# A change to a kernel

A Trainium2 kernel in Tile for eight cores. Each change is traced through the code before it is run; then its result is given, and at the end why.

## The inputs

From the reference program:

~~~python
D_MODEL = 1024
BATCH = 1
SEQ = 1024
DEPTH = 1
HEAD_DIM = 64
N_HEADS_A = 8
N_KV_A = 2
GQA_GROUP = N_HEADS_A // N_KV_A
N_HEADS_B = 8
WIDTH_A = N_HEADS_A * HEAD_DIM
WIDTH_B = N_HEADS_B * HEAD_DIM
KV_WIDTH_A = N_KV_A * HEAD_DIM
IN_WIDTH = WIDTH_A + 2 * KV_WIDTH_A + 3 * WIDTH_B
D_FF = 2816
CONV_WIDTH = 3
GRID_W = 64
ROPE_THETA = 10000.0
ROPE_AXIS_DIM = HEAD_DIM // 2
Q_BLOCK = 128
DIL_BLOCK = 64
DILATED_PATTERNS = ((128, 1), (512, 4), (2048, 16))
NORM_EPS = 1e-6
NEG_INF = -1e30
kernel_name = "hybrid_gqa_axialrope_dilated_alibi_convffn"
_drawn_inputs = setup_float32
def setup_float32(seed: int = 0) -> dict:
    key = jax.random.key(0)
    ks = jax.random.split(key, 16)
    f32 = jnp.float32
    def gain(k, n):
        return 1.0 + 0.05 * jax.random.normal(k, (n,), f32)
    return {
        "x": jax.random.normal(ks[0], (BATCH, SEQ, D_MODEL), f32),
        "norm1_g": gain(ks[1], D_MODEL),
        "w_in": jax.random.normal(ks[2], (D_MODEL, IN_WIDTH), f32) * D_MODEL ** -0.5,
        "qa_norm_g": gain(ks[3], HEAD_DIM),
        "ka_norm_g": gain(ks[4], HEAD_DIM),
        "qb_norm_g": gain(ks[5], HEAD_DIM),
        "kb_norm_g": gain(ks[6], HEAD_DIM),
        "outa_norm_g": gain(ks[7], WIDTH_A),
        "outb_norm_g": gain(ks[8], WIDTH_B),
        "w_out": jax.random.normal(ks[9], (WIDTH_A + WIDTH_B, D_MODEL), f32) * (WIDTH_A + WIDTH_B) ** -0.5,
        "norm2_g": gain(ks[10], D_MODEL),
        "w_up": jax.random.normal(ks[11], (D_MODEL, 2 * D_FF), f32) * D_MODEL ** -0.5,
        "conv_w": jax.random.normal(ks[12], (CONV_WIDTH, 2 * D_FF), f32) * CONV_WIDTH ** -0.5,
        "conv_b": 0.02 * jax.random.normal(ks[13], (2 * D_FF,), f32),
        "w_down": jax.random.normal(ks[14], (D_FF, D_MODEL), f32) * D_FF ** -0.5,
    }
def setup_float32(seed=0):
    import zlib
    import numpy as np
    out = dict(_drawn_inputs(seed))
    spreads = {}
    factors = {'conv_b': 4.717}
    for name, (base, spread) in spreads.items():
        noise = np.random.default_rng([zlib.crc32(name.encode()), seed]).standard_normal(out[name].shape)
        drawn = base * np.exp(spread * noise) if base else spread * noise
        out[name] = __import__('jax').numpy.asarray(drawn.astype(out[name].dtype))
    for name, factor in factors.items():
        out[name] = (out[name] * factor).astype(out[name].dtype)
    return out
def setup_inputs():
    return {k: jnp.asarray(v).astype(jnp.bfloat16) for k, v in setup_float32(0).items()}
~~~

## The kernel

This version passes the check below.

~~~python
import contextlib
import numpy as np
import concourse.bass as bass
from concourse import mybir
BF = mybir.dt.bfloat16
F32 = mybir.dt.float32
I32 = mybir.dt.int32
A = mybir.AluOpType
AF = mybir.ActivationFunctionType
AX = mybir.AxisListType
ET = mybir.EngineType
EPS = 1e-6
NEG = -1e30
LIMIT = 0x41A00000
GRP = [list(range(8))]
def input_shard_spec():
    return {}
def _bf16(a):
    return np.ascontiguousarray(a.astype(mybir.dt.np(BF)))
def _tables():
    rows = 1024 // 64
    row = np.repeat(np.arange(rows, dtype=np.float32), 64)
    col = np.tile(np.arange(64, dtype=np.float32), rows)
    inv = (np.float32(10000.0) ** (-np.arange(0, 32, 2, dtype=np.float32) / 32)).astype(np.float32)
    ar, ac = row[:, None] * inv[None], col[:, None] * inv[None]
    cr, sr, cc, sc = np.cos(ar), np.sin(ar), np.cos(ac), np.sin(ac)
    C = np.concatenate([cr, cr, cc, cc], 1)
    S = np.concatenate([-sr, sr, -sc, sc], 1)
    cs = np.stack([C, S], 1).reshape(8, 128, 2, 64).transpose(1, 2, 0, 3)
    p = np.arange(128)[:, None]
    b = np.zeros((8, 128, 640), np.float64)
    for h in range(8):
        slope = 2.0 ** (-(h + 1))
        d = np.arange(256)[None] - 64 - p
        b[h, :, :256] = np.where(np.abs(d) <= 64, -slope * np.abs(d), NEG)
        for i in range(3):
            d = np.arange(128)[None] + 128 * (1 - i) - p
            m = (np.abs(d) <= 64).astype(np.float64) + (d % 4 == 0)
            b[h, :, 256 + 128 * i : 384 + 128 * i] = np.where(
                m > 0, -slope * 4 * np.abs(d) + np.log(np.maximum(m, 1)), NEG
            )
    return _bf16(cs), _bf16(b), _bf16(np.exp(b)), _bf16(np.eye(128))
def kernel(tc, ins, outs):
    nc = tc.nc
    V, S, G, T = nc.vector, nc.scalar, nc.gpsimd, nc.tensor
    cs_np, bias_np, exp_np, id_np = _tables()
    d_cs = nc.inline_tensor(cs_np, name="rope_tab")
    d_bias = nc.inline_tensor(bias_np, name="bias_tab")
    d_exp = nc.inline_tensor(exp_np, name="expbias_tab")
    d_id = nc.inline_tensor(id_np, name="ident_tab")
    es = contextlib.ExitStack()
    def sbp(st, name, side="left", bufs=1):
        return st.enter_context(tc.sbuf_pool(name=name, bufs=bufs, side=side, reuse_waits="tile"))
    def psp(st, name, side="left", bufs=1):
        return st.enter_context(tc.psum_pool(name=name, bufs=bufs, side=side, reuse_waits="tile"))
    with es:
        cst = sbp(es, "cst")
        wts = sbp(es, "wts")
        ident = cst.tile([128, 128], BF, name="ident")
        vecT = cst.tile([128, 4, 44], F32, name="vecT")
        taps = cst.tile([128, 11, 4, 3, 33], BF, name="taps")
        gT = cst.tile([128, 3, 8], F32, name="gT")
        blk = cst.tile([128, 128], BF, name="blk")
        onesD = cst.tile([128, 128], BF, name="onesD")
        epsc = cst.tile([128, 1], F32, name="epsc")
        send = [cst.tile([128, 8, 66 + 2 * h], BF, name=f"send{h}") for h in range(2)]
        recv = [cst.tile([128, 8, 66 + 2 * h], BF, name=f"recv{h}") for h in range(2)]
        xown = [cst.tile([128, 8, 66 + 2 * h], BF, name=f"xown{h}") for h in range(2)]
        wout = wts.tile([128, 8, 1024], BF, name="wout")
        wup = [wts.tile([128, 8, 2, 256], BF, name=f"wup{i}") for i in range(11)]
        ea = contextlib.ExitStack()
        att = sbp(ea, "att", "right")
        pap = sbp(ea, "pap", "right", 5)
        eb = contextlib.ExitStack()
        p1 = sbp(eb, "p1")
        wk = sbp(eb, "wk", bufs=2)
        vec = att.tile([44, 4, 128], BF, name="vec")
        vg = att.tile([8, 3, 128], BF, name="vg")
        gq = p1.tile([128, 4, 64], BF, name="gq")
        gr = p1.tile([1, 4, 64], BF, name="gr")
        w_sb = p1.tile([128, 8, 6, 64], BF, name="w_sb")
        tab = p1.tile([128, 2, 8, 64], BF, name="tab")
        xT = p1.tile([128, 8, 1056], BF, name="xT")
        ropeC = p1.tile([128, 8, 2, 64], BF, name="ropeC")
        ropeS = p1.tile([128, 8, 2, 64], BF, name="ropeS")
        gsw = p1.tile([128, 2, 64], BF, name="gsw")
        ebt = att.tile([128, 640], BF, name="ebt")
        bias = att.tile([128, 640], BF, name="bias")
        def loadx(t):
            nc.sync.dma_start_transpose(
                out=xT[:, :, 16 + 128 * t : 144 + 128 * t], in_=ins["x"][0, 128 * t : 128 * t + 128, :]
            )
        S.preload_act_table_set("natural_log_exp_and_others")
        pida = nc.scalar.partition_id()
        loadx(0)
        G.dma_start(out=ident[:], in_=d_id[:])
        G.dma_start(out=vg[0:8, 0, :], in_=ins["norm1_g"].rearrange("(j p) -> j p", p=128))
        pid = nc.sync.partition_id()
        pidv = nc.vector.partition_id()
        wi = ins["w_in"]
        wqb = wi[:, 768:2304].rearrange("(k p) (i c) -> p k i c", p=128, i=3)
        wkv = wi[:, 512:768].rearrange("(k p) (i c) -> p k i c", p=128, i=2)
        wqa = wi[:, 0:512].rearrange("(k p) c -> p k c", p=128)
        pidg = nc.gpsimd.partition_id()
        for n in range(12):
            kk, i = n // 6, n % 6
            ks = slice(4 * kk, 4 * kk + 4)
            q, r = (nc.sync, pid) if n in (4, 5, 8, 9) else (G, pidg) if n in (6, 7) else (S, pida)
            if i == 0:
                src = wqa[:, ks, bass.ds(r * 64, 64)]
            elif i % 2:
                src = wqb[:, ks, i // 2, bass.ds(r * 64, 64)]
            else:
                src = wkv[:, ks, i // 2 - 1, bass.ds((r // 4) * 64, 64)]
            q.dma_start(out=w_sb[:, ks, i, :], in_=src)
        for n, g in enumerate(["qa_norm_g", "qb_norm_g", "ka_norm_g", "kb_norm_g"]):
            G.dma_start(out=gr[:, n, :], in_=ins[g][:].rearrange("(o d) -> o d", o=1))
        loadx(1)
        nc.sync.dma_start(out=tab[:], in_=d_cs[:])
        for t in range(2, 8):
            loadx(t)
        nc.sync.dma_start(out=ebt[:], in_=d_exp[bass.ds(pid, 1), :, :].rearrange("o p f -> (o p) f"))
        nc.sync.dma_start(out=bias[:], in_=d_bias[bass.ds(pid, 1), :, :].rearrange("o p f -> (o p) f"))
        wo = ins["w_out"].rearrange("(two r p) n -> two p r n", two=2, p=64)
        for r in range(0, 8, 2):
            for two in range(2):
                nc.sync.dma_start(out=wout[64 * two : 64 * two + 64, r : r + 2, :], in_=wo[two, :, r : r + 2, :])
        wu = ins["w_up"].rearrange("(k p) (g n) -> g p k n", p=128, g=2)
        for i in range(11):
            for g in range(2):
                for k in range(0, 8, 2):
                    nc.sync.dma_start(
                        out=wup[i][:, k : k + 2, g, :], in_=wu[g][:, k : k + 2, 256 * i : 256 * i + 256]
                    )
        ec = contextlib.ExitStack()
        with ea:
            qTA = att.tile([128, 1024], BF, name="qTA")
            kTA = att.tile([128, 1024], BF, name="kTA")
            qTB = att.tile([128, 1024], BF, name="qTB")
            kTB = att.tile([128, 1024], BF, name="kTB")
            vv = att.tile([128, 8, 4, 64], BF, name="vv")
            vB4 = att.tile([128, 8, 128], BF, name="vB4")
            cab = att.tile([128, 2], F32, name="cab")
            cmx = att.tile([128, 1], F32, name="cmx")
            can = att.tile([128, 2], F32, name="can")
            gmx = p1.tile([128, 4], F32, name="gmx")
            gB = p1.tile([128, 64], BF, name="gB")
            gBT = att.tile([128, 1], F32, name="gBT")
            man = lambda *e: tc.manual_schedule(engines=set(e))
            two = psp(es, "two", bufs=2)
            big = psp(ea, "big", "right", 2)
            po = psp(ea, "po", "right", 1)
            def bank():
                return two.tile([128, 512], F32, name="pt", tag="pt")
            def bankb():
                return two.tile([128, 8, 128], BF, name="ptb", tag="pt")
            def pair():
                return big.tile([128, 2, 512], F32, name="ps", tag="ps")
            def small(src, rows, n):
                ps = bankb()
                for s in range(n):
                    T.transpose(ps[:, s, 0:rows], src[0:rows, s, :], ident[0:rows, 0:rows])
                return ps[:, 0:n, 0:rows]
            def warm(n):
                ps = bank()
                for _ in range(n):
                    T.matmul(ps[:, 0:128], ident[:], ident[:], start=True, stop=True)
            kr = kTB[:].rearrange("d (m r) -> d r m", r=4)
            qr = qTB[:].rearrange("d (m r) -> d r m", r=4)
            WIN = [
                [(1, 0, 0), (2, 0, 256), (0, 1, 0), (3, 1, 192), (4, 1, 384)],
                [(5, 0, 0), (6, 0, 256), (7, 1, 0), (4, 1, 192), (3, 1, 384)],
            ]
            mx = att.tile([128, 32], F32, name="mx")
            nm = att.tile([1, 2, 1024], BF, name="nm")
            one = att.tile([1, 128], BF, name="one")
            mxb = att.tile([128, 24], BF, name="mxb")
            rc = att.tile([128, 512], F32, name="rc")
            rcb = rc[:].bitcast(BF).rearrange("p (a b) -> p a b", a=2)
            def span(h, t):
                lo, hi = max(128 * t - 64, 512 * h, 0), min(128 * t + 192, 512 * h + 512)
                return lo, hi, lo - 128 * t + 64
            class Attention:
                def __init__(self, h, slow, o=None):
                    self.h, self.slow, self.o, self.P = h, slow, o or [None, None], {}
                    self.nB = 0
                    self.steps = [("a", 0), ("a", 1), ("a", 2), ("b1", 0), ("b2", 0), ("a", 3)]
                    if h:
                        self.steps = [("b1", 0), ("b2", 0), ("a", 0), ("a", 1), ("a", 2), ("a", 3)]
                def scores(self, n, weigh=True, split=False):
                    kind, i = self.steps[n]
                    h, slow, q0 = self.h, self.slow, 512 * self.h
                    ps = None if split or slow else pair()
                    if slow:
                        return self.slow_scores(n)
                    P = pap.tile([128, 2, 512], BF, name="P", tag="P")
                    self.P[n] = P
                    f = lambda ap: ap.rearrange("p a b -> p (a b)")
                    if kind == "a":
                        for u in range(2):
                            t = 2 * i + u
                            o = bank() if split else ps[:, u, :]
                            T.matmul(o[:], kTA[:, 128 * t : 128 * t + 128], qTA[:, q0 : q0 + 512], start=True, stop=True)
                            if split:
                                S.activation(P[:, u, :], o[:], AF.Exp)
                        if not split:
                            S.activation(P[:], ps[:], AF.Exp)
                    elif kind == "b1":
                        for t, bk, off in WIN[h]:
                            lo, hi, e0 = span(h, t)
                            o = ps[:, bk, off : off + hi - lo]
                            T.matmul(o, kTB[:, 128 * t : 128 * t + 128], qTB[:, lo:hi], start=True, stop=True)
                        S.activation(f(P[:])[:, 0:960], f(ps[:])[:, 0:960], AF.Exp)
                    else:
                        for r in range(4):
                            for a in range(2):
                                o = ps[:, r // 2, 256 * (r % 2) + 128 * a : 256 * (r % 2) + 128 * a + 128]
                                T.matmul(
                                    o, kr[:, r, 128 * a : 128 * a + 128], qr[:, r, 128 * h : 128 * h + 128], start=True, stop=True
                                )
                        S.activation(P[:], ps[:], AF.Exp)
                    if weigh:
                        self.weigh(n)
                def slow_scores(self, n):
                    kind, i = self.steps[n]
                    h, q0 = self.h, 512 * self.h
                    P = self.P[n] = rcb
                    nmr = nm[:, 1].rearrange("o (m r) -> o r m", r=4)
                    def part(o, k, q, m, b=None):
                        T.matmul(o, k, q, start=True, stop=False)
                        if b is not None:
                            T.matmul(o, ident[:], b, start=False, stop=False)
                        T.matmul(o, one[0:1, 0:128], m, start=False, stop=True)
                    pq = pair()
                    for u in range(2):
                        ps = pq[:, u, :]
                        if kind == "a":
                            t = 2 * i + u
                            part(ps[:], kTA[0:64, 128 * t : 128 * t + 128], qTA[0:64, q0 : q0 + 512], nm[:, 0, q0 : q0 + 512])
                            w = 512
                        elif kind == "b1":
                            w = 0
                            for t, bk, off in WIN[h]:
                                if bk == u:
                                    lo, hi, e0 = span(h, t)
                                    w = off + hi - lo
                                    part(
                                        ps[:, off:w], kTB[0:64, 128 * t : 128 * t + 128], qTB[0:64, lo:hi], nm[:, 1, lo:hi],
                                        bias[:, e0 : e0 + hi - lo],
                                    )
                        else:
                            e0 = 256 + 128 * (1 - h)
                            w = 512
                            for r in (2 * u, 2 * u + 1):
                                for a in range(2):
                                    c = 256 * (r % 2) + 128 * a
                                    part(
                                        ps[:, c : c + 128], kr[0:64, r, 128 * a : 128 * a + 128],
                                        qr[0:64, r, 128 * h : 128 * h + 128], nmr[:, r, 128 * h : 128 * h + 128],
                                        bias[:, e0 + 128 * a : e0 + 128 * a + 128],
                                    )
                        S.activation(P[:, u, 0:w], ps[:, 0:w], AF.Exp)
                def weigh(self, n):
                    kind, h = self.steps[n][0], self.h
                    if self.slow or kind == "a":
                        return
                    P = self.P[n]
                    if kind == "b1":
                        V.tensor_tensor(
                            P[:, 0].rearrange("p (a b) -> p a b", a=2),
                            P[:, 0].rearrange("p (a b) -> p a b", a=2),
                            ebt[:, 0:256].unsqueeze(1).to_broadcast([128, 2, 256]),
                            A.mult,
                        )
                        for t, bk, off in WIN[h][2:]:
                            lo, hi, e0 = span(h, t)
                            o = P[:, bk, off : off + hi - lo]
                            V.tensor_tensor(o, o, ebt[:, e0 : e0 + hi - lo], A.mult)
                    else:
                        e0 = 256 + 128 * (1 - h)
                        g = lambda ap: ap.rearrange("p b (r c) -> p (b r) c", r=2)
                        V.tensor_tensor(g(P[:]), g(P[:]), ebt[:, e0 : e0 + 256].unsqueeze(1).to_broadcast([128, 4, 256]), A.mult)
                def to_b(self, out, lhsT, rhs):
                    self.nB += 1
                    T.matmul(out, lhsT, rhs, start=(self.nB == 1), stop=(self.nB == 13), skip_group_check=True)
                def values(self, n):
                    kind, i = self.steps[n]
                    w = 0 if kind == "a" else 1
                    if self.o[w] is None:
                        self.o[w] = po.tile([128, 512], F32, name=f"o{w}", tag=f"o{w}")
                    oA, oB = self.o
                    h, q0, P = self.h, 512 * self.h, self.P.pop(n)
                    f = lambda ap: ap.rearrange("p a d -> p (a d)")
                    if kind == "a":
                        for u in range(2):
                            t = 2 * i + u
                            T.matmul(oA[:], f(vv[:, t, 0:2, :]), P[:, u, :], start=(t == 0), stop=(t == 7))
                    elif kind == "b1":
                        for t, bk, off in WIN[h]:
                            lo, hi, _e = span(h, t)
                            self.to_b(oB[:, lo - q0 : hi - q0], f(vv[:, t, 2:4, :]), P[:, bk, off : off + hi - lo])
                    else:
                        ov = oB[:].rearrange("p (m r) -> p r m", r=4)
                        for r in range(4):
                            for a in range(2):
                                c = 256 * (r % 2) + 128 * a
                                self.to_b(ov[:, r, :], vB4[:, 2 * r + a, :], P[:, r // 2, c : c + 128])
                def all(self):
                    for n in range(6):
                        self.scores(n)
                        self.values(n)
            def maxima():
                V.memset(one[:], 1.0)
                for t in range(8):
                    for u in range(2):
                        ps = bank()
                        T.matmul(
                            ps[:], qTA[0:64, 128 * t : 128 * t + 128], kTA[0:64, 512 * u : 512 * u + 512], start=True, stop=True
                        )
                        V.reduce_max(mx[:, 2 * t + u : 2 * t + u + 1], ps[:], AX.X)
                    pb = bank()
                    lo, hi = max(128 * t - 64, 0), min(128 * t + 192, 1024)
                    e0 = lo - 128 * t + 64
                    n = hi - lo
                    T.matmul(pb[:, 0:n], qTB[0:64, 128 * t : 128 * t + 128], kTB[0:64, lo:hi], start=True, stop=False)
                    T.matmul(pb[:, 0:n], ident[:], bias[:, e0 : e0 + n], start=False, stop=True)
                    V.reduce_max(mx[:, 16 + t : 17 + t], pb[:, 0:n], AX.X)
                    pb = bank()
                    r, a = t // 2, t % 2
                    for b in range(2):
                        i = 1 - (b - a)
                        o = pb[:, 128 * b : 128 * b + 128]
                        T.matmul(
                            o, qr[0:64, r, 128 * a : 128 * a + 128], kr[0:64, r, 128 * b : 128 * b + 128], start=True, stop=False
                        )
                        T.matmul(o, ident[:], bias[:, 256 + 128 * i : 384 + 128 * i], start=False, stop=True)
                    V.reduce_max(mx[:, 24 + t : 25 + t], pb[:, 0:256], AX.X)
                m2 = mx[:, 0:16].rearrange("p (t u) -> p t u", u=2)
                V.tensor_tensor(mxb[:, 0:8], m2[:, :, 0], m2[:, :, 1], A.max)
                V.tensor_copy(mxb[:, 8:24], mx[:, 16:32])
                for i in range(3):
                    for u in range(2):
                        row = bank()[0:1, :]
                        for t in range(4):
                            k = 8 * i + 4 * u + t
                            T.matmul(row[:, 128 * t : 128 * t + 128], mxb[:, k : k + 1], ident[:], start=True, stop=True)
                        if i < 2:
                            V.tensor_scalar(nm[:, i, 512 * u : 512 * u + 512], row, -1.0, None, A.mult)
                        else:
                            nv = nm[:, 1].rearrange("o (m r) -> o r m", r=4)[:, 2 * u : 2 * u + 2]
                            V.scalar_tensor_tensor(nv, row.rearrange("o (r m) -> o r m", r=2), -1.0, nv, A.mult, A.min)
            def spare():
                i = len(spares) % 2
                spares.append(po.tile([128, 512], F32, name=f"o{i}", tag=f"o{i}"))
                return spares[-1]
            spares = []
            at_ = lambda w: slice(64 * w, 64 * w + 64)
            def flat(t):
                return t[:].rearrange("p a b -> p (a b)")[:, 0:512]
            def inverse(o, E):
                num, rb = flat(x1[1]), flat(hT[1])
                for w in range(2):
                    S.activation(rc[at_(w), :], o[w][at_(1 - w), :], AF.Ln)
                for w in range(2):
                    (S.copy if E is S else E.tensor_copy)(num[at_(w)], o[w][at_(w), :])
                S.activation(rb, rc[:], AF.Exp, scale=-1.0)
            def scaled(h):
                V.tensor_tensor(
                    send[h][:, :, 2:66],
                    flat(x1[1]).rearrange("p (t c) -> p t c", c=64),
                    flat(hT[1]).rearrange("p (t c) -> p t c", c=64),
                    A.mult,
                )
            psP, qns, psTs, chain, sxs = {}, {}, {}, {}, {}
            def squares(t):
                sx = sxs[t] = wk.tile([128, 8, 128], BF, name=f"sx{t % 2}")
                xt = xT[:, :, 16 + 128 * t : 144 + 128 * t]
                if t % 2:
                    S.activation(sx[:], xt, AF.Square)
                else:
                    (G if t else V).tensor_tensor(sx[:], xt, xt, A.mult)
            def project(t, k0=0, k1=8):
                if t % 2 == 0 and k0 == 0:
                    psP[t // 2] = pair()
                ps = psP[t // 2]
                for k in range(k0, k1):
                    T.matmul(
                        ps[:, t % 2, 0:384],
                        xT[:, k, 16 + 128 * t : 144 + 128 * t],
                        w_sb[:, k].rearrange("p i c -> p (i c)"),
                        start=(k == 0),
                        stop=(k == 7),
                        skip_group_check=True,
                    )
                if k1 == 8:
                    sx = sxs.pop(t)
                    for k in range(8):
                        T.matmul(
                            ps[:, t % 2, 384:385], sx[:, k], onesD[:, 0:1], start=False, stop=(k == 7), skip_group_check=True
                        )
            def norms1(tp):
                ps = psP[tp]
                mm = wk.tile([128, 2, 5], F32, name="mm")
                e2 = wk.tile([128, 2], F32, name="e2")
                m4 = wk.tile([128, 2, 4], F32, name="m4")
                sq = wk.tile([128, 2, 256], BF, name="sq")
                r5 = wk.tile([128, 2, 5], F32, name="r5")
                S.activation(sq[:], ps[:, :, 0:256], AF.Square)
                V.tensor_scalar(mm[:, :, 4], ps[:, :, 384], EPS, None, A.add)
                V.tensor_scalar(e2[:], ps[:, :, 384], EPS, EPS * EPS, A.mult, A.add)
                V.tensor_reduce(m4[:], sq[:].rearrange("p t (h d) -> p t h d", d=64), AX.X, A.add)
                V.scalar_tensor_tensor(
                    mm[:, :, 0:4], m4[:], 1.0 / 64, e2[:].unsqueeze(2).to_broadcast([128, 2, 4]), A.mult, A.add
                )
                chain[tp] = (mm, r5)
            def norms2(tp):
                mm, r5 = chain[tp]
                S.activation(mm[:], mm[:], AF.Ln)
                S.activation(r5[:], mm[:], AF.Exp, scale=-0.5)
            def norms3(tp):
                qn = qns[tp] = wk.tile([128, 2, 2, 2, 64], BF, name="qn")
                V.tensor_tensor(
                    qn[:].rearrange("p u n a d -> p u (n a) d"),
                    psP[tp][:, :, 0:256].rearrange("p u (h d) -> p u h d", d=64),
                    chain[tp][1][:, :, 0:4].unsqueeze(3).to_broadcast([128, 2, 4, 64]),
                    A.mult,
                )
                V.tensor_tensor(
                    vv[:, 2 * tp : 2 * tp + 2, 0:4:3, :],
                    psP[tp][:, :, 256:384].rearrange("p u (h d) -> p u h d", d=64),
                    chain[tp][1][:, :, 4:5].unsqueeze(3).to_broadcast([128, 2, 2, 64]),
                    A.mult,
                )
            def norms4(tp):
                t0 = 2 * tp
                t1 = wk.tile([128, 4, 64], BF, name="t1")
                qa = qns[tp][:, :, :, 0, :].rearrange("p u n d -> p (u n) d")
                V.tensor_tensor(t1[:], qa, ropeC[:, t0 : t0 + 2].rearrange("p u n d -> p (u n) d"), A.mult)
                t2 = wk.tile([128, 4, 64], BF, name="t2")
                hv = lambda ap: ap.rearrange("p u (b h i) -> p u b h i", b=2, h=2)
                for h in range(2):
                    V.tensor_tensor(
                        hv(t2[:])[:, :, :, h, :],
                        hv(qa)[:, :, :, 1 - h, :],
                        hv(ropeS[:, t0 : t0 + 2].rearrange("p u n d -> p (u n) d"))[:, :, :, h, :],
                        A.mult,
                    )
                V.tensor_tensor(qa, t1[:], t2[:], A.add)
            def turnq(tp):
                qn = qns[tp]
                psq = po.tile([128, 512], F32, name=f"o{tp % 2}", tag=f"o{tp % 2}")[:, 0:256].bitcast(BF)
                psq = psTs["q", tp] = psq.rearrange("p (n u c) -> p n u c", n=2, u=2)
                for u in range(2):
                    for n in range(2):
                        T.transpose(psq[:, n, u, :], qn[:, u, n].rearrange("p a d -> p (a d)"), ident[:])
            def evac(tp, which, E):
                psq = psTs["q", tp]
                cs = slice(256 * tp, 256 * tp + 256)
                B = which[1] == "B"
                src = psq[64 * B : 64 * B + 64, int(which[0] == "k")].rearrange("p t c -> p (t c)")
                dst = {"kA": kTA, "kB": kTB, "qA": qTA, "qB": qTB}[which][0:64, cs]
                if which == "kB":
                    if E is S:
                        S.mul(dst, src, gBT[64:128, 0:1])
                    else:
                        E.tensor_scalar(dst, src, gBT[64:128, 0:1], None, A.mult)
                elif E is S:
                    S.copy(dst, src)
                else:
                    E.tensor_copy(dst, src)
            def bound(p):
                if p == 1:
                    V.tensor_reduce(gmx[:], gq[:], AX.X, A.max, apply_absolute_value=True)
                elif p == 2:
                    V.scalar_tensor_tensor(cab[:], gmx[:, 0:2], 64 * 1.02, gmx[:, 2:4], A.mult, A.mult)
                    V.tensor_scalar(can[:], cab[:], -1.0, None, A.mult)
                    V.tensor_reduce(cmx[:], cab[:], AX.X, A.max)
                    V.tensor_scalar(kTA[64:65, :], qTA[64:65, :], can[64:65, 0:1], None, A.mult)
                    V.tensor_scalar(kTB[64:65, :], qTB[64:65, :], can[64:65, 1:2], None, A.mult)
            def classes(a):
                pv = psTs["v", a] = bank()[:, 0:256].rearrange("p (r d) -> p r d", r=4)
                for i in range(4):
                    for r in range(4):
                        T.matmul(
                            pv[32 * i : 32 * i + 32, r, :], ident[:, r:128:4], vv[:, 4 * a + i, 3, :], start=True, stop=True,
                            tile_position=(0, 32 * i),
                        )
            def evacv(a):
                V.tensor_copy(vB4[:].rearrange("p (r a) d -> p a r d", a=2)[:, a, :, 64:128], psTs.pop(("v", a)))
            def scale_w(E, k):
                w = w_sb[:, k].rearrange("p i c -> p (i c)")
                if E is S:
                    S.mul(w, w, gT[:, 0, k : k + 1])
                else:
                    E.tensor_scalar(w, w, gT[:, 0, k : k + 1], None, A.mult)
            with man(ET.PE, ET.Activation, ET.DVE, ET.Pool):
                V.memset(onesD[:], 1.0 / 1024)
                for t, c in ((qTA, 1.0), (qTB, 1.0), (kTA, 0.0), (kTB, 0.0)):
                    V.memset(t[64:128, :], c)
                V.memset(blk[:], 0.0)
                V.memset(blk[0:64, 0:64], 1.0 / 512)
                V.memset(blk[64:128, 64:128], 1.0 / 512)
                V.memset(epsc[:], EPS)
                G.memset(vv[:, :, 1:3, :], 1.0)
                G.memset(vB4[:, :, 0:64], 1.0)
                warm(2)
                V.tensor_copy(gT[:, 0:1, :], small(vg[:, 0:1, :], 8, 1))
                warm(22)
                for k in range(4):
                    scale_w(S if k == 1 else V, k)
                project(0, 0, 4)
                warm(4)
                squares(0)
                for k in range(4, 8):
                    scale_w(S if k == 6 else V, k)
                project(0, 4, 8)
                pg = bank()
                T.matmul(pg[:, 0:256], onesD[0:1, :], gr[:].rearrange("o n d -> o (n d)"), start=True, stop=True)
                pgv = pg[:, 0:256].rearrange("p (n d) -> p n d", d=64)
                V.tensor_scalar(gq[:, 0:2, :], pgv[:, 0:2, :], 128.0, None, A.mult)
                V.tensor_scalar(gq[:, 2:4, :], pgv[:, 2:4, :], 1024.0, None, A.mult)
                V.tensor_tensor(gB[:], gq[:, 1, :], gq[:, 3, :], A.mult)
                gv = gq[:].rearrange("p (n two) d -> p n two d", two=2)[:, :, 0, :]
                sw = lambda ap: ap.rearrange("p n (b h i) -> p (n b) h i", b=2, h=2)
                for h in range(2):
                    V.tensor_copy(
                        sw(gsw[:])[:, :, h, :],
                        gq[:].rearrange("p (n two) (b h i) -> p n two b h i", two=2, b=2, h=2)[:, :, 0, :, 1 - h, :],
                    )
                squares(1)
                G.memset(xT[:, :, 14:16], 0.0)
                G.memset(xT[:, :, 1040:1042], 0.0)
                for h in range(2):
                    G.memset(send[h][:], 0.0)
                squares(2)
                project(1)
                ps = bankb()
                T.transpose(ps[0:64, 0, :], gB[:], ident[:])
                G.dma_start(out=vg[0:8, 1, :], in_=ins["norm2_g"].rearrange("(j p) -> j p", p=128))
                G.dma_start(out=vg[0:8, 2, 0:64], in_=ins["outa_norm_g"].rearrange("(j p) -> j p", p=64))
                G.dma_start(out=vg[0:8, 2, 64:128], in_=ins["outb_norm_g"].rearrange("(j p) -> j p", p=64))
                G.dma_start(out=vec[0:44, 0:3, :], in_=ins["conv_w"].rearrange("w (j p) -> j w p", p=128))
                G.dma_start(out=vec[0:44, 3, :], in_=ins["conv_b"].rearrange("(j p) -> j p", p=128))
                for n in range(2):
                    V.tensor_tensor(ropeC[:, :, n, :], tab[:, 0], gv[:, n : n + 1, :].to_broadcast([128, 8, 64]), A.mult)
                for n in range(2):
                    V.tensor_tensor(ropeS[:, :, n, :], tab[:, 1], gsw[:, n : n + 1, :].to_broadcast([128, 8, 64]), A.mult)
                V.tensor_copy(gBT[64:128, :], ps[0:64, 0, 0:1])
                def spread(w):
                    for g in range(2):
                        for j in range(2):
                            G.tensor_copy(
                                taps[:, :, 2 * g + j, w, :],
                                vecT[:, w, 22 * g + j : 22 * g + 22 : 2].unsqueeze(2).to_broadcast([128, 11, 33]),
                            )
                att0 = Attention(0, False)
                for p in range(1, 4):
                    norms1(p - 1)
                    squares(2 * p + 1)
                    if p < 3:
                        squares(2 * p + 2)
                    project(2 * p)
                    if p == 2:
                        S.copy(gT[:, 1:3, :], small(vg[:, 1:3, :], 8, 2))
                        S.copy(vecT[:], small(vec[:], 44, 4))
                        for w in range(3):
                            spread(w)
                    if p > 1:
                        turnq(p - 2)
                    if p == 3:
                        classes(0)
                    norms2(p - 1)
                    if p > 1:
                        evac(p - 2, "kA", V)
                        evac(p - 2, "qA", S)
                        evac(p - 2, "qB", S)
                        evac(p - 2, "kB", S)
                    if p == 3:
                        evacv(0)
                    norms3(p - 1)
                    if p < 3:
                        bound(p)
                    norms4(p - 1)
                    project(2 * p + 1)
                cregm = nc.values_load(
                    cmx[0:1, 0:1].bitcast(I32),
                    engines=[ET.PE, ET.DVE],
                    skip_runtime_bounds_check_because="only compared with a constant",
                )
                creg = nc.values_load(
                    cmx[0:1, 0:1].bitcast(I32),
                    engines=[ET.PE, ET.Activation, ET.DVE],
                    skip_runtime_bounds_check_because="only compared with a constant",
                )
                norms1(3)
                att0.scores(0, split=True)
                turnq(2)
                evac(2, "kA", V)
                evac(2, "kB", V)
                norms2(3)
                att0.scores(1)
                norms3(3)
                att0.scores(2, split=True)
                norms4(3)
                att0.scores(3, False)
                turnq(3)
                evac(3, "kB", V)
                evac(3, "kA", S)
                evac(2, "qA", V)
                evac(2, "qB", V)
                evac(3, "qB", V)
                evac(3, "qA", V)
                cc = ec.enter_context(tc.collective(replica_groups=GRP, shared_outs=[recv[0][:], recv[1][:]], sems=2))
                with tc.If(cregm > LIMIT, preferred_fallthrough_block=False):
                    maxima()
                att0.scores(4, False)
                att0.scores(5)
                att0.values(0)
                att0.weigh(3)
                classes(1)
                evacv(1)
                att0.values(1)
                for h in range(2):
                    V.tensor_copy(xown[h][:], xT[:, :, bass.ds(pidv * 64 + 512 * h + 14, 66 + 2 * h)])
                att0.weigh(4)
                at = Attention(1, False, [bank(), bank()])
                at.scores(0)
                att0.values(2)
                at.scores(1)
            eb.close()
            ffl = sbp(es, "ffl")
            wdn = ffl.tile([128, 22, 1024], BF, name="wdn")
            wd = ins["w_down"].rearrange("(j p) n -> p j n", p=128)
            for j in range(22):
                for c in range(2):
                    nc.sync.dma_start(out=wdn[:, j, 512 * c : 512 * c + 512], in_=wd[:, j, 512 * c : 512 * c + 512])
            NT = [64, 66]
            NW = [66, 68]
            x1 = [ffl.tile([128, 8, 66 + 2 * h], BF, name=f"x1{h}") for h in range(2)]
            hT = [ffl.tile([128, 8, 66 + 2 * h], BF, name=f"hT{h}") for h in range(2)]
            sq1 = ffl.tile([128, 8, 68], BF, name="sq1")
            xg = ffl.tile([128, 8, 68], BF, name="xg")
            mixn = ffl.tile([128, 8, 68], BF, name="mixn")
            rr = [ffl.tile([128, 68], BF, name=f"rr{i}") for i in range(2)]
            rf = ffl.tile([128, 68], F32, name="rf")
            def rstd(h, ps, out):
                W = NW[h]
                S.activation(rf[:, 0:W], ps[:, 0:W], AF.Ln, bias=epsc[:])
                S.activation(out[:, 0:W], rf[:, 0:W], AF.Exp, scale=-0.5)
            def gain(k):
                return lambda n: gT[:, k, :].unsqueeze(2).to_broadcast([128, 8, n])
            def tail1(h, parts, new=bank):
                W = NW[h]
                rv = recv[h][:, :, 0:W]
                if 0 in parts:
                    if h:
                        S.activation(sq1[:, :, 0:W], rv, AF.Square)
                    else:
                        V.tensor_tensor(sq1[:, :, 0:W], rv, rv, A.mult)
                if 1 in parts:
                    (G if h else V).tensor_tensor(xg[:, :, 0:W], rv, gain(2)(W), A.mult)
                if 2 in parts:
                    ps = new()
                    for k in range(8):
                        T.matmul(ps[:, 0:W], blk[:], sq1[:, k, 0:W], start=(k == 0), stop=(k == 7))
                    rstd(h, ps, rr[0])
                    V.tensor_tensor(mixn[:, :, 0:W], xg[:, :, 0:W], rr[0][:, 0:W].unsqueeze(1).to_broadcast([128, 8, W]), A.mult)
            def tail2(h, m0, new=bank):
                W = NW[h]
                px = new()
                pv = px[:, 0 : 4 * W].rearrange("p (m w) -> p m w", m=4)
                for i in range(4):
                    m = m0 + i
                    for k in range(8):
                        T.matmul(pv[:, i, :], wout[:, k, 128 * m : 128 * m + 128], mixn[:, k, 0:W], start=(k == 0), stop=(k == 7))
                V.tensor_tensor(x1[h][:, m0 : m0 + 4, 0:W], pv, xown[h][:, m0 : m0 + 4, 0:W], A.add)
                xv = x1[h][:, m0 : m0 + 4, 0:W]
                S.activation(sq1[:, m0 : m0 + 4, 0:W], xv, AF.Square)
                (G if h else V).tensor_tensor(
                    xg[:, m0 : m0 + 4, 0:W], xv, gT[:, 1, m0 : m0 + 4].unsqueeze(2).to_broadcast([128, 4, W]), A.mult
                )
            def tail3(h):
                W = NW[h]
                ps = bank()
                for k in range(8):
                    T.matmul(ps[:, 0:W], onesD[:], sq1[:, k, 0:W], start=(k == 0), stop=(k == 7))
                rstd(h, ps, rr[1])
                V.tensor_tensor(hT[h][:, :, 0:W], xg[:, :, 0:W], rr[1][:, 0:W].unsqueeze(1).to_broadcast([128, 8, W]), A.mult)
            def halo(h):
                s = send[h]
                V.tensor_copy(s[:, 1:8, 0:2], s[:, 0:7, 64:66])
                if h:
                    V.tensor_copy(s[:, 0, 0:2], send[0][:, 7, 64:66])
                    V.tensor_copy(s[:, 0:7, 66:68], s[:, 1:8, 2:4])
            def exchange(h):
                inc = cc.remote_dma_broadcast_einops(
                    recv[h][:], send[h][:], remote_sem=cc.sems[h], rearrange="R p S f -> S p R f"
                )
                cc.wait_inc(cc.sems[h], inc, acquire=[recv[h][:]])
            with man(ET.PE, ET.Activation, ET.DVE):
                att0.values(3)
                att0.values(5)
                att0.values(4)
                with tc.If(creg > LIMIT, preferred_fallthrough_block=False):
                    Attention(0, True, att0.o).all()
                inverse(att0.o, V)
                scaled(0)
                halo(0)
                exchange(0)
                at.scores(2)
                at.values(0)
                at.scores(3)
                at.values(1)
                at.scores(4)
                tail1(0, (0, 1))
                at.values(2)
                at.scores(5)
                at.values(3)
                at.values(4)
                tail1(0, (2,), spare)
                at.values(5)
                with tc.If(creg > LIMIT, preferred_fallthrough_block=False):
                    Attention(1, True, at.o).all()
                inverse(at.o, S)
                tail2(0, 0, spare)
                tail2(0, 4, spare)
                scaled(1)
                halo(1)
                exchange(1)
        ec.close()
        ffr = sbp(es, "ffr", "right")
        fw = sbp(es, "fw", "right", 2)
        fc = sbp(es, "fc", "right", 12)
        fg = sbp(es, "fg", "right", 4)
        act = [ffr.tile([128, 22, 64 + 2 * h], BF, name=f"act{h}") for h in range(2)]
        yT = ffr.tile([128, 8, 66], BF, name="yT")
        osb = [ffr.tile([66, 1024], BF, name=f"osb{h}") for h in range(2)]
        pu = psp(es, "pu", "right", 3)
        pd = psp(es, "pd", "right", 1)
        held = {}
        half = []
        def add2():
            if half:
                h, i, c, m = half.pop()
                b = 22 + 2 * i
                if h == 0 or i in (6, 7, 9):
                    V.tensor_tensor(c[:], c[:], m[:, :, 2, :], A.add)
                    G.tensor_tensor(
                        c[:, 2:4], c[:, 2:4], vecT[:, 3, b : b + 2].unsqueeze(2).to_broadcast([128, 2, NT[h]]), A.add
                    )
                else:
                    V.tensor_tensor(c[:, 0:2], c[:, 0:2], m[:, 0:2, 2, :], A.add)
                    for j in range(2):
                        V.scalar_tensor_tensor(
                            c[:, 2 + j], m[:, 2 + j, 2, :], vecT[:, 3, b + j : b + j + 1], c[:, 2 + j], A.add, A.add
                        )
        ups = {}
        def upmm(h, i, k0=0, k1=8):
            W = NW[h]
            if k0 == 0:
                ups[h, i] = pu.tile([128, 512], F32, name="pu", tag="pu")
            pv = ups[h, i][:, 0 : 4 * W].rearrange("p (c w) -> p c w", c=4)
            src = xg if h == 0 and i < 3 else hT[h]
            for g in range(2):
                for j in range(2):
                    for k in range(k0, k1):
                        T.matmul(
                            pv[:, 2 * g + j, :],
                            wup[i][:, k, g, 128 * j : 128 * j + 128],
                            src[:, k, 0:W],
                            start=(k == 0 and (k1 == 8 or 2 * g + j == 0)),
                            stop=(k == 7),
                            skip_group_check=True,
                        )
        def up(h, i, then=None):
            W, n = NW[h], NT[h]
            raw = h == 0 and i < 3
            if (h, i) not in ups:
                upmm(h, i)
            pv = ups.pop((h, i))[:, 0 : 4 * W].rearrange("p (c w) -> p c w", c=4)
            u = fw.tile([128, 4, W], BF, name="u", tag="u")
            if raw:
                V.tensor_tensor(u[:], pv, rr[1][:, 0:W].unsqueeze(1).to_broadcast([128, 4, W]), A.mult)
            else:
                S.copy(u[:], pv)
            if then:
                then()
            m = fw.tile([128, 4, 3, n], BF, name="m", tag="m")
            ua = u[:]
            q = n // 2
            c = fc.tile([128, 4, n], BF, name="c", tag="c")
            halves = [(0, 2), (2, 4)] if (h, i) == (1, 10) else [(0, 4)]
            for a, b in halves:
                win = bass.AP(ua.tensor, ua.offset + a * W, [ua.ap[0], [W, b - a], [1, 3], [q, 2], [1, q]])
                V.tensor_tensor(
                    m[:, a:b].rearrange("p c t (r n) -> p c t r n", r=2),
                    win,
                    taps[:, i, a:b, :, 0:q].unsqueeze(3).to_broadcast([128, b - a, 3, 2, q]),
                    A.mult,
                )
            if h == 0 or i == 0:
                add2()
            for a, b in halves:
                V.tensor_tensor(c[:, a:b], m[:, a:b, 0, :], m[:, a:b, 1, :], A.add)
            held[h, i] = c
            half.append((h, i, c, m))
            if h:
                add2()
        def glu(h, i):
            n = NT[h]
            c = held.pop((h, i))
            ge = fg.tile([128, 2, n], BF, name="ge", tag="ge")
            for j in range(2):
                b = 2 * i + j
                S.activation(ge[:, j], c[:, j], AF.Gelu_apprx_tanh, bias=vecT[:, 3, b : b + 1])
            E = V if (h, i) == (1, 10) else G
            E.tensor_tensor(act[h][:, 2 * i : 2 * i + 2, :], c[:, 2:4], ge[:], A.mult)
        d0 = pd.tile([128, 8, 64], F32, name="d0")
        d1 = [pd.tile([128, 512], F32, name=f"d1{i}") for i in range(2)]
        g1 = [(d1[0][:], 0), (d1[1][:], 4), (d0[:].rearrange("p m w -> p (m w)"), 6)]
        g1 = [g1[0]] * 4 + [g1[1]] * 2 + [g1[2]] * 2
        dv = [
            [d0[:, m, :] for m in range(8)],
            [t[:, 66 * (m - b) : 66 * (m - b) + 66] for m, (t, b) in enumerate(g1)],
        ]
        def down(h, j, m0=0, m1=8):
            for m in range(m0, m1):
                first = j == 0 and (m == 0 or (h == 1 and m in (4, 6)))
                T.matmul(
                    dv[h][m], wdn[:, j, 128 * m : 128 * m + 128], act[h][:, j, :], start=first, stop=(j == 21), skip_group_check=True
                )
        def rows(h, m0, m1):
            n = NT[h]
            if h == 0:
                src = d0[:, m0:m1, :]
            else:
                src = g1[m0][0][:, 0 : 66 * (m1 - m0)].rearrange("p (m w) -> p m w", w=66)
            V.tensor_tensor(yT[:, m0:m1, 0:n], src, x1[h][:, m0:m1, 1 : 1 + n], A.add)
        def cols(h, m0, m1):
            n = NT[h]
            ps = bankb()
            w = 128 * (m1 - m0)
            for m in range(m0, m1):
                T.transpose(ps[0:n, m - m0, :], yT[:, m, 0:n], ident[:])
            dst, src = osb[h][0:n, 128 * m0 : 128 * m1], ps[0:n].rearrange("p m c -> p (m c)")[:, 0:w]
            if h and m0:
                V.tensor_copy(dst, src)
            else:
                S.copy(dst, src)
        M = (ET.PE, ET.Activation, ET.DVE, ET.Pool)
        out = outs[0][0]
        pend = []
        def step(h, i, glus, keep=0, then=None):
            up(h, i, then)
            for _ in range(glus):
                if len(pend) > keep:
                    glu(*pend.pop(0))
            pend.append((h, i))
        with man(*M):
            upmm(0, 0, 0, 4)
            upmm(0, 1, 0, 4)
            upmm(0, 0, 4, 8)
            tail3(0)
            upmm(0, 1, 4, 8)
            upmm(0, 2)
            for i in range(11):
                if i == 9:
                    upmm(0, 9)
                    tail3(1)
                step(0, i, 0 if i < 10 else 2)
                if i == 0:
                    tail1(1, (0, 1))
                if i == 3:
                    tail1(1, (2,))
                if i in (6, 7):
                    tail2(1, 4 * (i - 6))
            for i in range(3):
                step(1, i, 2)
                if i == 2:
                    for j in range(3):
                        down(0, j)
        all0 = wout[0:64]
        all1 = [wup[c][0:66].rearrange("p k g n -> p k (g n)") for c in range(3)]
        with tc.collective(replica_groups=GRP, shared_outs=[all0] + all1, sems=5) as c2, man(*M):
            def gather(dst, src, i):
                inc = c2.remote_dma_broadcast_einops(dst, src, remote_sem=c2.sems[i], repeat="R p f -> S p R f")
                c2.wait_inc(c2.sems[i], inc, acquire=[dst])
            def half_out(c):
                cs = slice(512 * c, 512 * c + 512)
                cols(0, 4 * c, 4 * c + 4)
                dst = all0[:, :, cs]
                gather(dst, osb[0][0:64, cs], c)
                nc.sync.dma_start(out=out[63:511, cs].rearrange("(r p) d -> p r d", p=64), in_=dst[:, 1:8, :])
                nc.sync.dma_start(out=out[0:63, cs], in_=dst[1:64, 0, :])
            for i in range(3, 8):
                step(1, i, 2)
                for j in range(3 * i - 6 + (i > 3), 3 * i - 2):
                    down(0, j)
            upmm(1, 8)
            for j in range(19, 22):
                down(0, j)
            rows(0, 0, 4)
            rows(0, 4, 8)
            step(1, 8, 2)
            upmm(1, 9, 0, 4)
            half_out(0)
            upmm(1, 9, 4, 8)
            step(1, 9, 2, 0, lambda: half_out(1))
            step(1, 10, 2)
            while pend:
                glu(*pend.pop(0))
            def send_out(c, m0, m1):
                cs = slice(128 * m0, 128 * m1)
                dst = all1[c][:, :, 0 : 128 * (m1 - m0)]
                gather(dst, osb[1][0:66, cs], 2 + c)
                nc.sync.dma_start(out=out[512:1024, cs].rearrange("(r p) d -> p r d", p=64), in_=dst[1:65])
                S.dma_start(out=out[511:512, cs], in_=dst[0:1, 0, :])
            for j in range(20):
                down(1, j, 0, 4)
            for j in range(20, 22):
                down(1, j, 0, 4)
            rows(1, 0, 4)
            for j in range(11):
                down(1, j, 4, 6)
            cols(1, 0, 4)
            send_out(0, 0, 4)
            for j in range(11, 22):
                down(1, j, 4, 6)
            rows(1, 4, 6)
            for j in range(8):
                down(1, j, 6, 8)
            cols(1, 4, 6)
            send_out(1, 4, 6)
            for j in range(8, 22):
                down(1, j, 6, 8)
            rows(1, 6, 8)
            cols(1, 6, 8)
            send_out(2, 6, 8)
~~~

## The check

Each version is built for the chip and then run in the instruction-level simulator with its race detector on. The run must end, and the outputs must be finite and agree with the reference within bounds. A version can fail by a data race, a semaphore race, a deadlock, NaN or inf, wrong values, a read of memory that it has not written, or a refusal by the build. The simulator fills memory that was never written with NaN and refuses most reads of bytes that still belong to an earlier tile. Tile gives a tile its slot at its first write; tiles of one tag take their slots in the order in which the code first writes them, while other ready work may be reordered; a deadlock over slots is found when the kernel is built.

## Change 1, to the kernel above

~~~diff
--- before.py
+++ after.py
@@ -823,9 +823,13 @@
             [d0[:, m, :] for m in range(8)],
             [t[:, 66 * (m - b) : 66 * (m - b) + 66] for m, (t, b) in enumerate(g1)],
         ]
+        def last():
+            t = pu.tile([128, 512], F32, name="pu", tag="pu")
+            g1[7] = (t[:], 7)
+            dv[1][7] = t[:, 0:66]
         def down(h, j, m0=0, m1=8):
             for m in range(m0, m1):
-                first = j == 0 and (m == 0 or (h == 1 and m in (4, 6)))
+                first = j == 0 and (m == 0 or (h == 1 and m in (4, 6, 7)))
                 T.matmul(
                     dv[h][m], wdn[:, j, 128 * m : 128 * m + 128], act[h][:, j, :], start=first, stop=(j == 21), skip_group_check=True
                 )
@@ -880,8 +884,8 @@
                     for j in range(3):
                         down(0, j)
         all0 = wout[0:64]
-        all1 = [wup[c][0:66].rearrange("p k g n -> p k (g n)") for c in range(3)]
-        with tc.collective(replica_groups=GRP, shared_outs=[all0] + all1, sems=5) as c2, man(*M):
+        all1 = [wup[c][0:66].rearrange("p k g n -> p k (g n)") for c in range(4)]
+        with tc.collective(replica_groups=GRP, shared_outs=[all0] + all1, sems=6) as c2, man(*M):
             def gather(dst, src, i):
                 inc = c2.remote_dma_broadcast_einops(dst, src, remote_sem=c2.sems[i], repeat="R p f -> S p R f")
                 c2.wait_inc(c2.sems[i], inc, acquire=[dst])
@@ -927,12 +931,20 @@
             for j in range(11, 22):
                 down(1, j, 4, 6)
             rows(1, 4, 6)
-            for j in range(8):
-                down(1, j, 6, 8)
+            for j in range(16):
+                down(1, j, 6, 7)
             cols(1, 4, 6)
             send_out(1, 4, 6)
-            for j in range(8, 22):
-                down(1, j, 6, 8)
-            rows(1, 6, 8)
-            cols(1, 6, 8)
-            send_out(2, 6, 8)
+            for j in range(16, 22):
+                down(1, j, 6, 7)
+            rows(1, 6, 7)
+            last()
+            for j in range(16):
+                down(1, j, 7, 8)
+            cols(1, 6, 7)
+            send_out(2, 6, 7)
+            for j in range(16, 22):
+                down(1, j, 7, 8)
+            rows(1, 7, 8)
+            cols(1, 7, 8)
+            send_out(3, 7, 8)
~~~

### Trace

1. The hunks, in order.
 - Hunk 1 adds `last()`. It takes a fourth-use tile of tag "pu" (3 bufs, PSUM), sets `g1[7]` and re-points `dv[1][7]` to its columns 0:66. `first` gains m = 7 for h = 1.
 - Hunk 2 makes `all1` four views, adding `wup[3][0:66]`. `shared_outs` gains that buffer and `sems` goes from 5 to 6.
 - Hunk 3 splits the final group (6, 8) into (6, 7) and (7, 8), with j ranges 0..15 and 16..21. It adds one `rows`/`cols`/`send_out` and calls `send_out(2, 6, 7)` and `send_out(3, 7, 8)`.

2. PSUM space and the slot for `last()`. `two` holds 2 banks and `pu` 3. In `pd`, d0 is 8*64*4 = 2048 bytes, one bank, and d1 takes two banks. That makes 8, and the diff adds no tag. Could the new "pu" tile wait for ever? Its first write is `down(1, 0, 7, 8)`. Earlier "pu" tiles are those of `upmm(0, 0..10)` and `upmm(1, 0..10)`, 22 in all, so the new one is the 23rd and takes the slot of (1, 8). `up(1, 8)` popped that tile and its `S.copy(u[:], pv)` read it, well before `step(1, 10, 2)`. No cycle forms.

3. Names and views. `g1` is a list after `g1 = [g1[0]] * 4 + ...`, so `g1[7] = (t[:], 7)` is a legal store and leaves `g1[6]` alone. `dv[1]` was built earlier as a list, so `dv[1][7] = t[:, 0:66]` replaces one entry. `last()` runs before any `down(1, j, 7, 8)`, and no h = 1 call touches m = 7 earlier: the ranges are (0,4), (4,6) and (6,7). `rows(1, 7, 8)` uses `g1[7][0][:, 0:66]`, the columns that were accumulated. `rows(1, 6, 7)` uses d0 flat columns 0:66, where `dv[1][6]` begins since 66*(6-6) = 0. Both shapes are [128, 1, 66], against `yT[:, m0:m1, 0:66]` and `x1[1][:, m0:m1, 1:67]`; x1[1] is 68 wide. These agree.

4. Accumulation flags. m = 6: at j = 0 `first` is true, so d0's bank has its bits cleared once; j = 1..20 accumulate; j = 21 stops. m = 7: at j = 0 `first` is true in a different bank, so the clear, which the Trainium skill's PSUM page puts over the whole 2 KiB bank and written quadrants, cannot harm m = 6. Without the added 7, stale bits from the (1, 8) up product would make the result accumulate on old data; the `first` line closes that. For h = 0, the `h == 1 and` guard keeps the packed group unchanged. The j ranges 0..15 then 16..21 cover all 22 for each m.

5. Bank traffic. `rows(1, 6, 7)` reads d0 on VectorE while TensorE begins m = 7 in a "pu" bank. These are different banks, so the collision rule is not touched. d0's h = 0 contents were read by `rows(0, 0, 4)` and `rows(0, 4, 8)` before `down(1, 0, 6, 7)` overwrites; this is the same tile, tracked as before.

6. `cols` for one block. For (6, 7): w = 128, one transpose into `ps[0:66, 0, :]`, then `V.tensor_copy` into `osb[1][0:66, 768:896]`. For (7, 8): columns 896:1024. `bankb` rotates over two slots of tag "pt", and each is emptied by its copy. The operands are PSUM to SBUF on VectorE, legal.

7. Semaphores. `gather(dst, ..., 2 + c)` gives indices 2, 3, 4, 5 for c = 0..3, and half_out uses 0 and 1. That is six, matching `sems=6`, each used once. No sharing of a semaphore results.

8. Destination shapes. `all1[c]` is [66, 8, 512]. c = 2 and c = 3 each take 0:128. The output slices `out[512:1024, cs]` from `dst[1:65]` and `out[511:512, cs]` from `dst[0:1, 0, :]` tile columns 768:896 and 896:1024 without overlap. Value layout holds.

9. Who still uses `wup[3]`? `upmm` reads `wup[i][:, k, g, ...]`. The reads for h = 1 come in `step(1, i, 2)`. Before the collective opens, the code runs `for i in range(3): step(1, i, 2)`, so i = 0, 1, 2 are finished: exactly the three buffers that the old `all1` lent. `wout` was last read in `tail2(1, 4)`, inside the earlier i = 7 trip. So every old shared buffer has its last local read before the `with`.

10. With the new list, the `with tc.collective(... shared_outs=[all0] + all1, sems=6)` also offers `wup[3]`. Inside it the first trip is `for i in range(3, 8): step(1, i, 2)`, and i = 3 calls `upmm(1, 3)`, 4*8 = 32 matmuls whose weights are `wup[3][:, k, g, 128*j:...]`, on all 128 partitions, including 0:66. The buffer is therefore lent to the peers while this core still has to read it. The eight cores' `send_out(3, 7, 8)` calls together write partitions 0:66, columns 0:128 of each row block of eight; these bytes are weights that `upmm(1, 3)` reads.

11. Is there another order between a peer's write and that read? The local Tile dependency puts this core's own `gather` and `wait_inc(..., acquire=[dst])` after the local read, but a peer's broadcast follows only the peer's instructions and the opening handshake. One candidate chain exists: this core's `half_out(0)` sends after `cols` transposes, which sit on TensorE behind `upmm(1, 3)`, and a peer that received all of semaphore 0 would know that read is over. For that to help, the peer's sixth broadcast must follow its own wait on semaphore 0.

12. The peer's last broadcast needs `osb[1][0:66, 896:1024]`, which comes from `down(1, j, 7, 8)`, `rows` and `cols`: all local data. The acquired `all0` columns are read only by `nc.sync.dma_start`, an SP queue outside the manual set `M`. No printed operand of the send depends on them. Where `wait_inc` places its wait is not printed; if it held the sending queue, the chain of step 11 would order the accesses. The printed lines show no such data dependency.

13. In time, the write comes long after the read in a balanced run, so the values would probably still be right. A race detector judges ordering rather than timing, so correct numbers do not save the version.

14. Forecast. The PSUM rearrangement, flags, slots, semaphore count and output indices all close. The fault met first is the remote write into `wup[3]`, whose permission is given at the collective's entry although `upmm(1, 3)` reads it afterwards. A data race is the most likely report. A builder complaint about reading a lent buffer is second, and a pass is possible should the waits sit on the sending queue.

Verdict before the run: it fails with a data race (chance of passing: 30 in 100).

### Result

The version failed with a data race.

~~~text
concourse.bass_interp.WorkerRaceCondition: Worker process crashed during simulation: 1 (exit code 1), 2 (exit code 1), 3 (exit code 1), 4 (exit code 1), 5 (exit code 1), 6 (exit code 1), 7 (exit code 1), 8 (exit code 1)
Worker 1 raised bass_rust.RaceCondition: Multi-core race on wup3_117: prior op issued by core 0, current op issued by core 4 (detected on core 0)
WRITE(wup3_117) without proper synchronization with prior op READ(wup3_117) which is core 0 PE instruction #1867, but this WRITE is only synchronized with core 0 PE instructions through #1810.
Prior Instruction I-4237 :  PE Ldweights in=[dt.bfloat16@wup3_117_set+2048:[[4096, 128], [1, 128]]] tile_size=(128, 128) tile_position=(0, 0)  layer=timed_kernel
Current Instruction I-2953 :  PL RemoteDMABroadcastHostgenTriggerAnt wait:S[DVE_88]>=254 out=[dt.bfloat16@wup3_117_set:[[4096, 66], [512, 8], [1, 128]]] in=[dt.bfloat16@osb1_1419_set+896:[[1024, 66], [1, 128]]] contiguous_bytes=256 remote_sem=108 remote_sem_name=collective_7_88 local_sem_update=SyncUpdate(sync_type='semaphore', id=133, ant_name='DMAHOSTGEN1_88', update_mode='sem-add-imm', update_value=16, update_reg=None) src_stride_d=0 src_stride_i=262144 src_stride_j=0 dst_stride_s=1024 dst_stride_i=262144 dst_stride_j=0 dim_i=66 dim_j=1 dst_shared=False cce=0 cce_dtype=0 replica_group_size= [cut]
Prior Instruction Traceback:
File "kernel.py", line 900, in kernel
step(1, i, 2)
File "kernel.py", line 858, in step
up(h, i, then)
File "kernel.py", line 779, in up
upmm(h, i)
File "kernel.py", line 767, in upmm
T.matmul(
Current Instruction Traceback:
File "kernel.py", line 950, in ti
~~~

## Trying a fix

Step 10 found it. Core 4's send of `osb1` +896 lands in core 0's `wup3_117`, whose weights PE #1867 reads; the write is ordered only through #1810. The fourth destination must be a buffer already finished at entry: unused columns 128:256 of `wup[2]` qualify (step 9).

~~~diff
--- before.py
+++ after.py
@@ -885,5 +885,5 @@
                         down(0, j)
         all0 = wout[0:64]
-        all1 = [wup[c][0:66].rearrange("p k g n -> p k (g n)") for c in range(4)]
+        all1 = [wup[c][0:66].rearrange("p k g n -> p k (g n)") for c in range(3)]
         with tc.collective(replica_groups=GRP, shared_outs=[all0] + all1, sems=6) as c2, man(*M):
             def gather(dst, src, i):
@@ -916,5 +916,6 @@
             def send_out(c, m0, m1):
                 cs = slice(128 * m0, 128 * m1)
-                dst = all1[c][:, :, 0 : 128 * (m1 - m0)]
+                o = 128 * (c == 3)
+                dst = all1[min(c, 2)][:, :, o : o + 128 * (m1 - m0)]
                 gather(dst, osb[1][0:66, cs], 2 + c)
                 nc.sync.dma_start(out=out[512:1024, cs].rearrange("(r p) d -> p r d", p=64), in_=dst[1:65])
~~~

Only `wup[0]` to `wup[2]` and `wout` are lent, all last read before the collective opens. Sends 2 and 3 write columns 0:128 and 128:256 of each 512-wide block, on semaphores 4 and 5 of six, as `half_out` already shares `all0`. The risk is a fault in the new PSUM tile or its flags that the race hid; the trace's steps 2 to 4 make that unlikely. Chance of passing: 90 in 100.

The patched version passed the check.

The pass confirms that no reported race remains with the last block in `wup[2]`; it was not run on a chip. The patch cures the fault without new order: the split, the sixth semaphore and all four sends stay, and only the separate fourth buffer goes. The cause's "must be a buffer already finished at entry" is too strong: `block_collective=True` on the `half_out(0)` wait would hold a core's later sends until every core's `half_out(0)`, sent after that core's `upmm(1, 3)`, has arrived. That version was not run. Neither hunk was tested alone.

## Why change 1 failed

The deciding rule combines the message with a settled tool fact. The message shows the peer's write ordered only up to a point before the read, and `c2.wait_inc`, called here without `block_collective=True`, executes nothing and holds no later send. Receiving `half_out(0)` therefore gives a peer no later point. Before the change, every lent buffer had the last local read of its weights before the opening.

On a chip, in a balanced run, the read would come long before any peer's last send, and nothing printed shows harm.

The trace in hindsight. The forecast was right, and by the real cause. Step 10 decided it. The overlap at columns 0:128 agrees with the reported offset: eight of the 32 matmuls, those with g = 0 and j = 0, load weights there.

Step 1 is false in "a fourth-use tile of tag "pu"": 11 + 11 tiles come before it, so it is the 23rd, as step 2 counts.

Step 4 is false about stale bits in the slot of (1, 8). `upmm(1, 8)` runs with k1 == 8, so each of its four column groups starts with `start=True`, and each such start clears the written-bits of the whole bank. After the last group only columns 204:272 have their bits set, so a first matmul of m = 7 into columns 0:66 would overwrite even without the added 7.

Step 9 is false in "The reads for h = 1 come in `step(1, i, 2)`" for i = 8 and i = 9, whose reads come in direct `upmm` calls; for `wup[3]` it holds.

Step 12 rightly left one point open, "Where `wait_inc` places its wait is not printed". By default it executes nothing, so the chain of step 11 does not close, and step 14's doubt about a pass is closed. The correct values that step 13 expects of the failing version were never seen, since its run ended at the race. The patched version's pass bears out step 14 on the PSUM rearrangement, flags, slots, semaphore count and output indices.

To carry over. When a buffer is added to a collective's `shared_outs`, check that the last local use of its old contents comes before the collective opens, or that some other order, such as a wait with `block_collective=True` on an exchange sent after that use, puts every peer's write after it. By default, a `wait_inc` on an earlier exchange of the same collective does not hold a peer's later sends whose operands do not touch what it acquires.
